# A change to a kernel

A Trainium2 kernel in raw Bass. Each change is traced through the code before it is run; then its result is given, and at the end why.

## The inputs

From the reference program:

~~~python
D_MODEL = 1024
BATCH = 1
SEQ = 256
DEPTH = 2
EPS = 1e-6
GRID_W = 64
D_MIX = D_MODEL
HEAD_DIM = 64
ATT_HEADS = (D_MIX // 2) // HEAD_DIM
ATT_KV_HEADS = 2
ATT_GROUP = ATT_HEADS // ATT_KV_HEADS
ATT_WIDTH = ATT_HEADS * HEAD_DIM
KV_WIDTH = ATT_KV_HEADS * HEAD_DIM
ATT_SCALE = HEAD_DIM ** -0.5
Q_BLOCK = 128
ROPE_THETA = 10000.0
ROPE_AXIS_DIM = HEAD_DIM // 2
HGRN_WIDTH = D_MIX // 4
HGRN_DK = 64
HGRN_DV = 64
HGRN_HEADS = HGRN_WIDTH // HGRN_DV
HGRN_CHUNK = 16
CONV_WIDTH = D_MIX - ATT_WIDTH - HGRN_WIDTH
CONV_KERNEL = 31
CONV_PAD = (CONV_KERNEL - 1) // 2
D_FF = 4 * D_MODEL
IN_COLS = ATT_WIDTH + 2 * KV_WIDTH + 5 * HGRN_WIDTH + 2 * CONV_WIDTH
N_A_LAYERS = DEPTH // 2
N_B_LAYERS = DEPTH - N_A_LAYERS
DN_ALPHA = (2.0 * DEPTH) ** 0.25
DN_BETA = (8.0 * DEPTH) ** -0.25
LN_EPS = 1e-5
HEAD_NORM_EPS = 1e-6
MIX_WIDTH = D_MODEL
MEM_LEN = 256
MEM_HEADS = 4
MEM_HEAD_DIM = D_MODEL // 16
MEM_WIDTH = MEM_HEADS * MEM_HEAD_DIM
GLA_HEADS = 4
GLA_GATE_RANK = 16
def setup_inputs(seed=0):
    out = dict(first_inputs(seed))
    for name, value in second_inputs(seed + 1).items():
        if name != "x":
            out[name + "_2"] = value
    return out
def setup_inputs(seed=0):
    import zlib
    import numpy as np
    out = dict(_drawn_inputs(seed))
    spreads = {}
    factors = {'q_norm': 5.952,
     'k_norm': 6.797,
     'conv_ln_b': 4.442,
     'a_b_gate_2': 8.0,
     'a_norm_g_2': 21.918}
    for name, (base, spread) in spreads.items():
        noise = np.random.default_rng([zlib.crc32(name.encode()), seed]).standard_normal(out[name].shape)
        drawn = base * np.exp(spread * noise) if base else spread * noise
        out[name] = jnp.asarray(drawn.astype(out[name].dtype))
    for name, factor in factors.items():
        out[name] = (out[name] * factor).astype(out[name].dtype)
    return out
~~~

## The kernel

This version passes the check below. Parts that the changes do not touch are left out, as marked.

~~~python
from contextlib import ExitStack
import numpy as np
import concourse.bass as bass
from concourse import mybir
F32 = mybir.dt.float32
BF16 = mybir.dt.bfloat16
F32R = mybir.dt.float32r
I32 = mybir.dt.int32
U32 = mybir.dt.uint32
ALU = mybir.AluOpType
ACT = mybir.ActivationFunctionType
AX = mybir.AxisListType
P = 128
TOK = 256
TT = TOK // P
D = 1024
KT = D // P
DEPTH = 2
HP = 2048
SLOTS = 4
# ... lines 21 to 32 left out
MEM_H = 4
SLOT_H = 6
# ... lines 35 to 42 left out
PAIRS = KEYS // 2
# ... lines 44 to 58 left out
N_IN, N_OUT, N_UP, N_DOWN = 10, 4, 16, 16
N_FIRST = [N_IN + N_OUT + 1 + N_UP + N_DOWN + (1 if l == 0 else 0) for l in range(DEPTH)]
N_MIX2, N_WQ, N_DENSE, N_SHARED = [11, 10], 8, 2 * PAIRS, 6
# ... lines 62 to 65 left out
HP_SECOND = [sum(N_FIRST), HP_SHARED + N_SHARED]
# ... lines 67 to 93 left out
    def mark(self, ins, s=None, n=1):
        s = self.own if s is None else s
        self.count[s.name] = self.count.get(s.name, 0) + n
        ins.then_inc(s, n)
        return self.count[s.name]
    def step(self, ins, s=None):
        s = self.own if s is None else s
        self.eng.wait_ge(s, self.mark(ins, s))
def build(nc, stream, x_in, mem_in, const_in, par_in, lb_in, par2_in, wg2_in, mask_in, lev_in, rows_in, sk_in, out):
    ctx = ExitStack()
    with ctx:
        sems = {}
        def sem(name):
            if name not in sems:
                sems[name] = ctx.enter_context(nc.semaphore(name))
            return sems[name]
# ... lines 110 to 119 left out
        HI = [at(f"hi{i}", [P, HP], F32R) for i in range(SLOTS)]
        LO = [at(f"lo{i}", [P, HP], F32R) for i in range(SLOTS)]
        XH = at("xh", [P, KT, TOK], F32R)
        XL = at("xl", [P, KT, TOK], F32R)
# ... lines 124 to 177 left out
        def flat(t):
            return t.rearrange("p a b -> p (a b)")
# ... lines 180 to 183 left out
        MIX2 = at("mix2", [P, KT, TOK])
# ... lines 185 to 268 left out
        PS = [ctx.enter_context(nc.psum_tensor(f"lin{i}", [P, 512], F32)) for i in range(4)]
        M = [ctx.enter_context(nc.psum_tensor(f"m{i}", [P, 512], F32)) for i in range(4)]
# ... lines 271 to 274 left out
        raw_loaded = [sem(f"raw_loaded{i}") for i in range(SLOTS)]
        bank_free = [sem(f"bank_free{i}") for i in range(4)]
        hi_ready, lo_ready, hp_used = sem("hi_ready"), sem("lo_ready"), sem("hp_used")
# ... lines 278 to 283 left out
        def reads_before(i):
            return sum(read_out[j] for j in range(i % 4, i, 4))
        def evicted(eng, i, it=0):
            eng.wait_ge(bank_free[i % 4], reads_before(i) + 1 + it)
        block = ctx.enter_context(nc.Block())
        @block.sync
        def _(sp):
# ... lines 291 to 296 left out
            with sp.Fori(1, rounds) as g:
                for i in range(SLOTS):
                    sp.wait_ge(lo_ready, g * SLOTS + (i + 1 - SLOTS))
                    sp.dma_start(RAW[:, i, :], stream[g * SLOTS + i]).then_inc(raw_loaded[i], 16)
            for i in range(SLOTS * rounds, N_HP):
                sp.wait_ge(lo_ready, i + 1 - SLOTS)
                sp.dma_start(RAW[:, i % SLOTS, :], stream[i]).then_inc(raw_loaded[i % SLOTS], 16)
# ... lines 304 to 364 left out
        def _(act):
            a = Steps(act, sem("act_step"))
            nxt = [0]
            def hi(i, it=0):
                act.wait_ge(raw_loaded[i % SLOTS], 16 * (i // SLOTS + 1) + it * 16)
                if i >= SLOTS:
                    act.wait_ge(hp_used, i + 1 - SLOTS + it * SLOTS)
                act.activation(HI[i % SLOTS][:], RAW[:, i % SLOTS, :], ACT.Copy).then_inc(hi_ready, 1)
            def hi_to(n):
                while nxt[0] < min(n, N_HP):
                    hi(nxt[0])
                    nxt[0] += 1
# ... lines 377 to 401 left out
            def mem_evict(g):
                i = HP_MEM[g]
                act.wait_ge(hp_used, i + 1)
                act.activation(KVM[g][:], PS[i % 4][:], ACT.Copy).then_inc(bank_free[i % 4], 1)
# ... lines 406 to 408 left out
            for l in range(DEPTH):
# ... lines 410 to 417 left out
                else:
                    hi_to(h0 + 3)
                    act.wait_ge(hp_used, h0)
# ... lines 421 to 435 left out
                for u in range(N_IN):
                    hi_to(h0 + u + 4)
                    i = h0 + u
                    act.wait_ge(hp_used, i + 1)
# ... lines 440 to 451 left out
                    ins.then_inc(bank_free[i % 4], 1)
# ... lines 453 to 474 left out
                def conv_silu(n):
                    if n == 4:
                        act.wait_ge(sem("cvar_done"), l + 1)
                        rstd(XX[:, 1, 0:256], PS[1][:, 256:512], 256, EPS, sem("crs_ready"))
# ... lines 479 to 482 left out
                    elif n == 6:
                        act.wait_ge(sem("mix_ready"), l + 1)
                        a.mark(act.activation(flat(XH[:, 4:8, :]), flat(MIXF[:, 4:8, :]), ACT.Copy), sem("mixh_ready"))
                eight_heads_act(act, a, l, more_diags, conv_silu)
                a.step(act.activation(flat(XH[:, 0:4, :]), flat(MIXF[:, 0:4, :]), ACT.Copy), sem("mixh_ready"))
# ... lines 488 to 496 left out
                hi_to(h1 + 2)
                xh_evict(1 + 2 * l, lambda k: par(l, "norm_mlp", k))
                mem_evict(2 * l)
                hi_to(h1 + 3)
                with act.Fori(0, N_UP // 4) as it:
                    for u in range(4):
                        hi(h1 + u + 3, it)
                        act.wait_ge(hp_used, h1 + u + 1 + it * 4)
                        act.wait_ge(sem("hid_ready"), 16 * l + u + 1 + it * 4)
                        act.activation(RB[:, u % 2, :], PS[(h1 + u) % 4][:], ACT.Relu).then_inc(bank_free[(h1 + u) % 4], 1)
# ... lines 507 to 510 left out
                hi_to(h1 + N_UP + N_DOWN + 2)
            for l in range(DEPTH):
                s0 = HP_SECOND[l]
                act.wait_ge(sem("x_ready"), 2 * l + 1)
                act.wait_ge(hp_used, HP_SHARED if l > 0 else s0)
# ... lines 516 to 518 left out
                hi_to(HP_SHARED + 2 if l > 0 else s0 + 3)
                xh_evict(4 + 2 * l)
                if l > 0:
                    for u in range(N_SHARED):
                        hi_to(HP_SHARED + u + 4)
                        i = HP_SHARED + u
                        act.wait_ge(hp_used, i + 1)
                        b = PS[i % 4]
# ... lines 527 to 530 left out
                        ins.then_inc(bank_free[i % 4], 1)
                def mixing_panel(u):
                    hi_to(s0 + u + 4)
                    i = s0 + u
                    act.wait_ge(hp_used, i + 1)
                    b = PS[i % 4]
                    if l == 0 and u >= 5:
                        t, j = (GV, u - 5) if u < 8 else (GR, u - 8)
                        ins = act.activation(t[:, :, 256 * j:256 * j + 256], b[:].rearrange("p (t n) -> p t n", t=2), ACT.Copy)
                    else:
                        t = (QM if u == 4 else GQ[:, 2 * u:2 * u + 2, :] if u < 2 else GK[:, 2 * u - 4:2 * u - 2, :]) if l == 0 \
                            else QM if u == 0 else QD[:, 2 * u - 2:2 * u, :]
                        ins = act.activation(flat(t[:] if t is QM else t), b[:], ACT.Copy)
                    ins.then_inc(bank_free[i % 4], 1)
                k96 = slice(0, GLA_K)
                if l == 0:
                    for u in range(4):
                        mixing_panel(u)
# ... lines 549 to 555 left out
                    mixing_panel(4)
# ... lines 557 to 561 left out
                    mixing_panel(5)
                else:
                    mixing_panel(0)
                p0 = 6 if l == 0 else 1
                attention_act(act, a, 16 + 4 * l, MEM_H, HEAD ** -0.5, lambda n: MIX2[64 * (n % 2):64 * (n % 2) + 64, 6 + n // 2, :],
                              lambda n: 64 * (n % 2), PM2, PT2,
                              panel=lambda n: mixing_panel(p0 + n))
                p1 = p0 + MEM_H + 1
                def mix_high(a0, a1):
                    a.mark(act.activation(flat(XH[:, a0:a1, :]), flat(MIX2[:, a0:a1, :]), ACT.Copy), sem(f"mix_high{l}"))
                if l == 0:
                    mix_high(6, 8)
                    hi_to(s0 + N_MIX2[l] + 3)
# ... lines 575 to 589 left out
                            a.step(ins)
                    rstd(SMALL[:, 48:56], SMALL[:, 48:56], GLA_V, EPS, sem("grs_ready"))
                    act.wait_ge(sem("got_done"), 1)
                    for kt in range(6):
                        ins = act.activation(XH[:, kt, :], M[kt // 2][:, 256 * (kt % 2):256 * (kt % 2) + 256], ACT.Copy, scale=P2[:, 4 + kt:5 + kt])
# ... lines 595 to 621 stand in the diff
                rstd(SMALL[:, 60:62], SMALL[:, 56:60].rearrange("p (t k) -> p t k", k=2)[:, :, 1], 1, LN_EPS, sem("ln_rstd"))
                def head_scores(h):
                    act.wait_ge(sem("keysc_done"), PH * l + h + 1)
                    a.mark(act.activation(SC[:, :, 2 * h:2 * h + 2, :], M[h % 4][:].rearrange("p (t s k) -> p t s k", t=TT, s=2), ACT.Copy), sem("keysc_ready"))
                act.wait_ge(sem("x_ready"), 2 * l + 2)
                act.dma_start(x_scr, X[:]).then_inc(sem("x_spilled"), 16)
                act.dma_start(SK[:], sk_in[l]).then_inc(sem("keys_loaded"), 16)
                hi_to(w0 + 3)
# ... lines 630 to 632 left out
                for u in range(N_WQ):
                    hi_to(w0 + u + 4)
                    i = w0 + u
                    act.wait_ge(hp_used, i + 1)
                    act.activation(flat(QP[:, 2 * u:2 * u + 2, :]), PS[i % 4][:], ACT.Copy).then_inc(bank_free[i % 4], 1)
# ... lines 638 to 642 left out
                def gelu(s):
                    act.wait_ge(hp_used, d0 + u_at(s) + 1)
                    if s >= AHEAD:
                        act.wait_ge(sem("al_ready"), s00 + s - AHEAD + 1)
                    elif s == TABLE_END:
                        for i in range(2):
                            act.wait_ge(sem(f"table_stored{i}"), 16 * (STORES // 2) * (l + 1))
                    act.activation(H[:, s % AHEAD, :], PS[s % 4][:], ACT.Gelu).then_inc(sem("ge_ready"), 1)
                def act_high(s):
                    act.wait_ge(sem("a_ready"), s00 + s + 1)
                    if s >= 2:
                        act.wait_ge(hp_used, d0 + v_at(s - 2) + 1)
# ... lines 655 to 667 left out
                for s in range(AHEAD):
                    hi_to(d0 + s + 4)
                    for c in range(2):
                        for k in units_at(s, KT * c, KT * c + KT):
# ... lines 672 to 702 left out
                hi_to(d0 + N_DENSE + 2)
                act.wait_ge(sem("ln_var"), 2 * l + 2)
                rstd(SMALL[:, 60:62], SMALL[:, 56:60].rearrange("p (t k) -> p t k", k=2)[:, :, 1], 1, LN_EPS, sem("ln_rstd"))
        def eight_heads_dve(dve, v, l, between):
# ... lines 707 to 748 left out
        def _(dve):
            v = Steps(dve, sem("dve_step"))
            nxt = [0]
            def lo(i, it=0):
                dve.wait_ge(hi_ready, i + 1 + it * 4)
                dve.tensor_tensor(LO[i % SLOTS][:], RAW[:, i % SLOTS, :], HI[i % SLOTS][:].bitcast(F32), ALU.subtract).then_inc(lo_ready, 1)
            def lo_to(n):
                while nxt[0] < min(n, N_HP):
                    lo(nxt[0])
                    nxt[0] += 1
# ... lines 759 to 774 left out
            def residual(h):
                for u in range(4):
# ... lines 777 to 779 left out
                    dve.wait_ge(hp_used, h + 3 + n)
                    xv = X[:, tt, 512 * n:512 * n + 512]
                    dve.tensor_tensor(xv, xv, PS[(h + u) % 4][:], ALU.add).then_inc(bank_free[(h + u) % 4], 1)
# ... lines 783 to 787 left out
            v.step(dve.tensor_tensor(LBS[:, 4:8], LBS[:, 4:8], LBS[:, 8:12], ALU.subtract), sem("lb_shifted"))
# ... lines 789 to 800 left out
            for l in range(DEPTH):
# ... lines 802 to 885 left out
                def mix_low(a, b, n):
                    dve.wait_ge(sem("mixh_ready"), n)
                    v.step(dve.tensor_tensor(flat(XL[:, a:b, :]), flat(MIXF[:, a:b, :]), flat(XH[:, a:b, :].bitcast(F32)), ALU.subtract), sem("mixl_ready"))
                def other_outputs(n):
# ... lines 890 to 897 left out
                    elif n == 2:
                        dve.wait_ge(sem("diag_used"), 2 * CONV_K * (l + 1))
                        for ct in range(2):
                            c = slice(256 * ct, 256 * ct + 256)
                            v.step(dve.tensor_scalar(AC[:, c], PS[1][:, c], par(l, "cb", ct), None, ALU.add), sem("cy0_ready"))
# ... lines 903 to 919 left out
                    elif n == 6:
                        dve.wait_ge(sem("ceg_ready"), l + 1)
                        v.step(dve.tensor_tensor(flat(MIXF[:, 6:8, :]), AC[:], EG[:], ALU.mult), sem("mix_ready"))
                    elif n == 7:
                        mix_low(4, 8, 2 * l + 1)
                lo_to(h0 + N_IN + N_OUT)
                eight_heads_dve(dve, v, l, other_outputs)
                mix_low(0, 4, 2 * l + 2)
                if l == 0:
                    for kp in range(4):
                        dve.wait_ge(sem("memh_ready"), kp + 1)
                        m = slice(2 * kp, 2 * kp + 2)
                        v.mark(dve.tensor_tensor(flat(MEML[:, m, :]), M[kp][:], flat(MEMH[:, m, :].bitcast(F32)), ALU.subtract), sem("meml_ready"))
                residual(h0 + N_IN)
                h1 = h0 + N_IN + N_OUT + 1
                norm_rows(XS2, 2 * l + 2)
                xl_evict(1 + 2 * l, lambda k: par(l, "norm_mlp", k))
                lo_to(h1 + 3)
                with dve.Fori(0, N_UP // 4) as it:
                    for u in range(4):
                        lo(h1 + u + 3, it)
                        dve.wait_ge(bank_free[(h1 + u) % 4], reads_before(h1 + u) + 1 + it)
# ... lines 942 to 945 left out
                        dve.tensor_tensor(flat(HL[:, at_, :]), SQ[:], flat(HH[:, at_, :].bitcast(F32)), ALU.subtract)\
# ... lines 947 to 952 left out
                lo_to(h1 + N_UP + N_DOWN + 2)
                residual(h1 + N_UP + N_DOWN - 4)
            STATS = SMALL[:, 64:112].rearrange("p (t c k) -> p t c k", t=TT, k=6)
            def layer_norm(n, chunks):
# ... lines 957 to 959 left out
                for tt in range(TT):
                    ins = dve.scalar_tensor_tensor(out=X[:, tt, :], in0=X[:, tt, :], scalar=SMALL[:, 56 + 2 * tt:57 + 2 * tt], in1=ROWS[:, 0, :],
                                                   op0=ALU.subtract, op1=ALU.mult)
# ... lines 963 to 984 left out
            for l in range(DEPTH):
                s0 = HP_SECOND[l]
                xl_evict(4 + 2 * l)
                lo_to(HP_SHARED + 2 if l > 0 else s0 + 3)
                if l == 0:
                    lo_to(s0 + 7)
# ... lines 991 to 997 left out
                    v.step(dve.tensor_tensor(flat(LG[k96]), flat(LG[k96]), flat(EXA[k96]), ALU.subtract))
                    v.step(dve.tensor_tensor_scan(flat(B[k96]), flat(SM[k96]), flat(LG[k96]), 0.0, ALU.mult, ALU.add))
                    bc = B[k96].rearrange("p h (n c) -> p (h n) c", c=GLA_C)
                    v.step(dve.tensor_tensor(KE[k96].rearrange("p h (n c) -> p (h n) c", c=GLA_C),
                                             bc[:, :, GLA_C - 1].unsqueeze(2).to_broadcast([GLA_K, 16, GLA_C]), bc, ALU.subtract), sem("cum_ready"))
                    lo_to(s0 + 8)
                    dve.wait_ge(sem("gexp_ready"), 1)
                    v.mark(dve.tensor_tensor(flat(KE[k96]), flat(KE[k96]), flat(GK[k96]), ALU.mult))
                    v.mark(dve.tensor_tensor(flat(KTD[k96]), flat(EXB[k96]), flat(GK[k96]), ALU.mult))
                    v.step(dve.scalar_tensor_tensor(out=flat(QTD[k96]), in0=flat(GQ[k96]), scalar=GLA_K ** -0.5, in1=flat(EXA[k96]),
                                                    op0=ALU.mult, op1=ALU.mult), sem("gqk_ready"))
                p0 = s0 + (6 if l == 0 else 1)
                lo_to(p0 + 3)
# ... lines 1011 to 1017 stand in the diff
                    dve.wait_ge(sem("gatt_done"), 1)
                    cm = cst("causal").unsqueeze(1).to_broadcast([P, 8, GLA_C])
                    v.step(dve.scalar_tensor_tensor(out=ATT[:], in0=cm, scalar=3.0e38, in1=M[0][:].rearrange("p (a c) -> p a c", c=GLA_C),
                                                    op0=ALU.mult, op1=ALU.min))
# ... lines 1022 to 1041 left out
                else:
# ... lines 1043 to 1052 left out
                    def slot_sum(n):
# ... lines 1054 to 1056 left out
                        c = 49 + 2 * (n % 2)
                        o = PD[:, (n // 2) % 2, n % 2, :]
                        v.mark(dve.reciprocal(SMALL[:, 53:54], SMALL[:, c:c + 1]))
                        v.step(dve.tensor_tensor(S3[:, n % 2, 0:256], S3[:, n % 2, 0:256], S3[:, n % 2, 256:512], ALU.add))
                        v.step(dve.tensor_tensor(S3[:, n % 2, 0:256], S3[:, n % 2, 0:256], S3[:, n % 2, 512:768], ALU.add))
# ... lines 1062 to 1073 stand in the diff
                        if kt % 2 == 0:
                            dve.wait_ge(sem("mix_high0"), kt // 2 + 2)
# ... lines 1076 to 1084 stand in the diff
                lo_to(w0)
                for u in range(4):
                    i = s0 + N_MIX2[l] + u
                    n, tt = divmod(u, 2)
                    if u >= 2:
                        lo_to(w0 + u - 1)
                    dve.wait_ge(hp_used, s0 + N_MIX2[l] + 3 + n)
                    xv = X[:, tt, 512 * n:512 * n + 512]
                    dve.scalar_tensor_tensor(out=xv, in0=xv, scalar=DN_ALPHA, in1=PS[i % 4][:], op0=ALU.mult, op1=ALU.add).then_inc(bank_free[i % 4], 1)
# ... lines 1094 to 1098 left out
                lo_to(w0 + 3)
# ... lines 1100 to 1118 left out
                v.step(dve.tensor_tensor(GX[:], BS[:], BS[:, :, 0:1].to_broadcast([P, TT * PH, TOPK]), ALU.subtract), sem("gx_shifted"))
                dve.wait_ge(lo_ready, d0 + POOL_LO)
                nxt[0] = d0 + POOL_LO
                lo_to(d0 + POOL_LO + 1)
# ... lines 1123 to 1128 left out
                v.mark(dve.tensor_tensor(BF[:, 3, :], BF[:, 3, :], BF[:, 1, :], ALU.subtract))
                v.step(dve.scalar_tensor_tensor(out=BF[:, 2, :], in0=BF[:, 2, :], scalar=FULL * TOPK / NARROW - FULL, in1=BF[:, 0, :],
                                                op0=ALU.subtract, op1=ALU.subtract))
                v.step(dve.tensor_tensor(BF[:, 2:4, :], BF[:, 2:4, :], WIDE[:].unsqueeze(1).to_broadcast([P, 2, TT * PH * TOPK]), ALU.mult))
                v.step(dve.tensor_tensor(JF[:].rearrange("p s g k -> p s (g k)"), BF[:, 0:2, :], BF[:, 2:4, :], ALU.add))
                lo_to(d0 + POOL_LO + 2)
                for side in range(2):
# ... lines 1136 to 1139 left out
                    lo_to(d0 + POOL_LO + (3 if side == 0 else 6))
# ... lines 1141 to 1143 left out
                    if side == 0:
                        lo_to(d0 + POOL_LO + 4)
# ... lines 1146 to 1150 left out
                lo_to(d0 + TABLE_AT + 1)
# ... lines 1152 to 1171 left out
                def act_low(s):
                    dve.wait_ge(sem("ah_ready"), s00 + s + 1)
                    dve.tensor_tensor(AL[s % 2][:], H[:, s % AHEAD, :], AH[s % 2][:].bitcast(F32), ALU.subtract).then_inc(sem("al_ready"), 1)
                for s in range(TABLE_AT, TABLE_END):
                    for k in units_at(s, 0, KT):
                        one_hots(k)
                    lo_to(d0 + s + 2)
                    for k in units_at(s, KT, 2 * KT):
                        one_hots(k)
                lo_to(d0 + AHEAD)
# ... lines 1182 to 1195 left out
                lo_to(d0 + N_DENSE + 2)
# ... lines 1197 to 1211 left out
        def _(pool):
# ... lines 1213 to 1222 left out
            for g in range(1, N_MEM):
                if g == 1:
                    pool.wait_ge(hp_used, HP_MEM[1] - 4)
                elif g == 2:
# ... lines 1227 to 1231 left out
            for l in range(DEPTH):
                d0 = HP_DENSE[l]
                w0, s00 = d0 - N_WQ, PAIRS * l
                pool.wait_ge(lo_ready, w0 + 3)
                for i in range(w0 + 3, d0 + POOL_LO):
                    pool.wait_ge(hi_ready, i + 1)
                    pool.tensor_tensor(LO[i % SLOTS][:], RAW[:, i % SLOTS, :], HI[i % SLOTS][:].bitcast(F32), ALU.subtract).then_inc(lo_ready, 1)
# ... lines 1239 to 1246 left out
        def _(pe):
            def warm(n, bank):
                for _ in range(n):
                    pe.matmul(bank[:, 0:256], cst("ident"), CST[:, 0:256], start=True, stop=True)
            def transposes(inst, src, ready, n=0, bank=M[0]):
                warm(n, bank)
# ... lines 1253 to 1259 left out
            def three(out_, ah, al, bh, bl, first, last, **kw):
                pe.matmul(out_, ah, bh, start=first, stop=False, **kw)
                pe.matmul(out_, ah, bl, start=False, stop=False, **kw)
                return pe.matmul(out_, al, bh, start=False, stop=last, **kw)
            def hp_wait(i, it=0, bank=True):
                pe.wait_ge(lo_ready, i + 1 + it * 4)
                if bank and reads_before(i) > 0:
                    pe.wait_ge(bank_free[i % 4], reads_before(i) + it)
            def half(i, modes, it=0, hh=XH, hl=XL, k0=0, first=True, last=True, between=lambda c: None, inst=None):
                hp_wait(i, it, first)
                def operand(start, k):
                    if inst is not None and start and k % 2 == 0:
                        pe.wait_ge(sem("xl_ready"), 4 * inst + k // 2 + 1)
                s, b = i % SLOTS, PS[i % 4]
                wh, wl = (t[s][:].rearrange("p (k n) -> p k n", k=KT) for t in (HI, LO))
                if modes == "rr":
                    for tt in range(TT):
                        for k in range(KT):
                            operand(tt == 0, k)
                            ins = three(b[:, 256 * tt:256 * tt + 256], hh[:, k0 + k, P * tt:P * tt + P], hl[:, k0 + k, P * tt:P * tt + P],
                                        wh[:, k, :], wl[:, k, :], first and k == 0 and (last or tt == 0), last and k == KT - 1, skip_group_check=not (first and last))
                else:
                    for c, mode in enumerate(modes):
                        if c == 1:
                            between(0)
                        n = slice(P * c, P * c + P)
                        if mode == "c":
                            for k in range(KT):
                                operand(c == 0, k)
                                ins = three(b[:, 256 * c:256 * c + 256], wh[:, k, n], wl[:, k, n], hh[:, k, :], hl[:, k, :], k == 0, k == KT - 1)
                        else:
                            for tt in range(TT):
                                for k in range(KT):
                                    ins = three(b[:, 256 * c + P * tt:256 * c + P * tt + P], hh[:, k, P * tt:P * tt + P], hl[:, k, P * tt:P * tt + P],
# ... lines 1294 to 1309 stand in the diff
                    g = g0 + n
                    if n >= 2:
                        pe.wait_ge(sem("exp_ready"), g - 1)
                    for qt in range(2):
                        ins = pe.matmul(M[g % 2][:, 256 * qt:256 * qt + 256], q(n)[:, P * qt:P * qt + P], k(n), start=True, stop=True)
# ... lines 1315 to 1338 left out
            def mem_panel(g):
                pe.wait_ge(*((sem("meml_ready"), 4) if g == 0 else (sem("memt_loaded"), 32 * g)))
                half(HP_MEM[g], "rr" if g % 2 else "cc", hh=MEMH, hl=MEML)
            for l in range(DEPTH):
# ... lines 1343 to 1346 left out
                def products(st):
# ... lines 1348 to 1352 left out
                    last = [None, None]
                    for d in range(2):
                        for ht in range(2):
                            for tt in range(TT):
                                for j in range(2):
                                    o, c = slice(64 * j, 64 * j + 64), 256 * ht
                                    to = M[j][:, 256 * d + P * ht:256 * d + P * ht + P]
                                    if 1 <= st <= LEVELS:
                                        m, t = 1 << (st - 1), slice(c + P * tt, c + P * tt + P)
                                        last[j] = pe.matmul(to[:, 64 * tt:64 * tt + 64].rearrange("p (b m) -> p b m", m=m), KS[o, d, t],
                                                            halves(QS[o, d, t], m)[:, :, 1 - d, :], start=True, stop=True)
                                    elif tt == 0:
                                        key, query = c + P * d, c + P * (d if st == 0 else 1 - d)
                                        kt, qt = (ACC[o, key:key + P], Q[o, query:query + P]) if st == 0 else                                             (KS[o, d, key:key + P], QS[o, d, query:query + P])
                                        last[j] = pe.matmul(to, kt, qt, start=True, stop=True)
                    for ins in last:
                        ins.then_inc(sem("hsc_done"), 1)
                def values(st):
                    pe.wait_ge(sem("hsm_ready"), 2 * (STEPS * l + st + 1))
                    last = [None, None]
                    for d in range(2):
                        for ht in range(2):
                            for tt in range(TT):
                                for j in range(2):
                                    o, c, h = slice(64 * j, 64 * j + 64), 256 * ht, 2 * ht + j
                                    sc = SS[:, st % 2, j, 256 * d + P * ht:256 * d + P * ht + P]
                                    if 1 <= st <= LEVELS:
                                        m = 1 << (st - 1)
                                        last[j] = pe.matmul(halves(M[3][o, c + P * tt:c + P * tt + P], m)[:, :, 1 - d, :], VR[:, tt, 64 * h:64 * h + 64],
                                                            sc[:, 64 * tt:64 * tt + 64].rearrange("p (b m) -> p b m", m=m),
                                                            start=False, stop=False, skip_group_check=True)
                                    elif tt == 0:
                                        query = c + P * (d if st == 0 else 1 - d)
                                        last[j] = pe.matmul(M[3][o, query:query + P], VR[:, d, 64 * h:64 * h + 64], sc, start=(st == 0 and d == 0 and ht == 0),
                                                            stop=(st > LEVELS), skip_group_check=True)
                    for ins in last:
# ... lines 1389 to 1480 left out
                for u in range(N_OUT):
# ... lines 1482 to 1491 left out
                    wide(h0 + N_IN + u, h0 + N_IN, u % 2, XH, XL, 4 - 4 * (u // 2), u < 2, u >= 2)
                h1 = h0 + N_IN + N_OUT + 1
                mem_panel(2 * l)
                transposes(1 + 2 * l, XS2, lambda: pe.wait_ge(sem("rows_ready"), 2 * l + 2), 2)
                with pe.Fori(0, N_UP // 4) as it:
                    for u in range(4):
                        half(h1 + u, "cc", it, inst=2 * l + 1 if u == 0 else None)
                h2 = h1 + N_UP
                for u in range(N_DOWN):
                    pe.wait_ge(sem("hid_ready"), 16 * l + 2 * (u // 2) + 4)
                    wide(h2 + u, h2, u % 2, HH, HL, 4 * (u // 2), u < 2, u >= N_DOWN - 2)
            k96 = slice(0, GLA_K)
            for l in range(DEPTH):
                s0 = HP_SECOND[l]
                transposes(4 + 2 * l, X, lambda: pe.wait_ge(sem("x_ready"), 2 * l + 1), 22 if l > 0 else 0, PS[3])
                warm(5, PS[3])
                if l > 0:
                    for u in range(N_SHARED):
                        half(HP_SHARED + u, "cc" if u < 3 else "rr", inst=6 if u == 0 else None)
                def mixing_panel(u):
                    half(s0 + u, "rr" if l == 0 and u >= 5 else "cc", inst=4 if l == 0 and u == 0 else None)
                if l == 0:
                    for u in range(4):
                        mixing_panel(u)
                    evicted(pe, s0)
# ... lines 1517 to 1521 left out
                    mixing_panel(4)
                    mixing_panel(5)
                    pe.wait_ge(sem("lsig_ready"), 1)
                else:
                    mixing_panel(0)
                    pe.wait_ge(sem("mix_loaded1"), 48)
                evicted(pe, s0 + (4 if l == 0 else 0))
                p0 = 6 if l == 0 else 1
                attention_pe(16 + 4 * l, MEM_H, lambda n: QM[64 * (n % 2):64 * (n % 2) + 64, n // 2, :],
                             lambda n: KVL[64 * (n % 2):64 * (n % 2) + 64, 256 * (n // 2):256 * (n // 2) + 256],
                             lambda n, kt: KVL[:, 512 + 256 * kt + 64 * n:512 + 256 * kt + 64 * n + 64], lambda n: 64 * (n % 2), PM2, PT2,
                             panel=lambda n: mixing_panel(p0 + n))
                p1 = p0 + MEM_H + 1
                pe.wait_ge(sem("o_ready"), 16 + MEM_H * (l + 1))
                if l == 0:
                    for u in range(4):
                        evicted(pe, s0 + N_MIX2[l] - 4 + u)
# ... lines 1539 to 1573 left out
                    warm(11, M[0])
# ... lines 1575 to 1580 left out
                else:
                    def slot_scores(n):
                        if n >= 1:
                            pe.wait_ge(sem("dsc_read"), n)
                        sl, qt = divmod(n, 2)
                        evicted(pe, s0 + 1 + (GROUPS * sl + GROUPS - 1) // 2)
                        for g in range(GROUPS):
                            ins = pe.matmul(M[g // 2][:, 256 * (g % 2):256 * (g % 2) + 256], QD[:, GROUPS * sl + g, P * qt:P * qt + P],
                                            KD[:, sl, :], start=True, stop=True)
# ... lines 1590 to 1599 stand in the diff
                        for kt in range(2):
# ... lines 1601 to 1620 stand in the diff
                transposes(5 + 2 * l, X, lambda: pe.wait_ge(sem("x_ready"), 2 * l + 2), 22 if l > 0 else 12)
                def head_scores(h):
                    evicted(pe, w0 + h)
                    if h >= 4:
                        pe.wait_ge(sem("keysc_ready"), PH * l + h - 3)
# ... lines 1626 to 1631 left out
                for u in range(N_WQ):
                    half(w0 + u, "cc", inst=5 + 2 * l if u == 0 else None)
# ... lines 1634 to 1647 left out
                def expert_in(i, b, ready, it=0, between=lambda q: None):
                    pe.wait_ge(lo_ready, d0 + i + 1 + it * 8)
                    if ready is not None:
                        pe.wait_ge(sem("ge_ready"), ready + it * 4)
                    wh, wl = (t[(d0 + i) % SLOTS][:].rearrange("p (k n) -> p k n", k=KT) for t in (HI, LO))
                    for c in range(2):
                        n = slice(P * c, P * c + P)
                        for k in range(KT):
                            between(KT * c + k)
                            ins = three(b[:, 256 * c:256 * c + 256], wh[:, k, n], wl[:, k, n], XH[:, k, :], XL[:, k, :], k == 0, k == KT - 1)
                    ins.then_inc(hp_used, 1)
                def expert_out(i, s, it=0, per=8):
                    pe.wait_ge(lo_ready, d0 + i + 1 + it * per)
                    pe.wait_ge(sem("al_ready"), s00 + s + 1 + it * 4)
                    vh, vl = (t[(d0 + i) % SLOTS][:].rearrange("p (b n) -> p b n", b=2) for t in (HI, LO))
                    for bi in range(2):
                        for tt in range(TT):
                            for n in range(2):
                                c = slice(512 * n, 512 * n + 512)
                                m = slice(256 * bi + P * tt, 256 * bi + P * tt + P)
                                ins = three(M[2 * tt + n][:], AH[s % 2][:, m], AL[s % 2][:, m], vh[:, bi, c], vl[:, bi, c], False, False, skip_group_check=True)
                    ins.then_inc(hp_used, 1)
                for s in range(AHEAD):
# ... lines 1671 to 1673 left out
                    expert_in(s, PS[s % 4], s00 + s - 3 if s >= 4 else None, between=units)
# ... lines 1675 to 1684 left out
                for n in range(4):
                    for j in range(4):
                        pe.matmul(M[n][:, P * j:P * j + P], cst("zero"), cst("zero"), start=(j == 0), stop=False, skip_group_check=True)
                with pe.Fori(0, (PAIRS - AHEAD) // 4) as it:
                    for j in range(4):
                        expert_out(AHEAD + 2 * j, j, it)
                        expert_in(AHEAD + 2 * j + 1, PS[j], s00 + AHEAD + j - 3, it)
# ... lines 1692 to 1694 left out
                for n in range(4):
                    ins = pe.matmul(M[n][:, 0:P], cst("zero"), cst("zero"), start=False, stop=True, skip_group_check=True)
                ins.then_inc(sem("f_done"), 1)
def _half_panels(w):
    n = w.shape[1]
    return w.reshape(KT, P, n // 256, 256).transpose(2, 1, 0, 3).reshape(n // 256, P, HP)
# ... lines 1701 to 1821 left out
~~~

## The check

Each version is built for the chip and then run in the instruction-level simulator with its race detector on. The run must end, and the outputs must be finite and agree with the reference within bounds. A version can fail by a data race, a semaphore race, a deadlock, NaN or inf, wrong values, a read of memory that it has not written, or a refusal by the build. The simulator fills memory that was never written with NaN and refuses most reads of bytes that still belong to an earlier tile. The race detector takes semaphore waits and drains, with what follows from them, as order. Queue order serves between TensorE's matmuls and transposes, except in the row-tile case below; on another engine it does not order a compute instruction's write after an earlier compute instruction's read, whatever the distance. It also counts as data races, when nothing orders them, two engines on one PSUM bank and 32-partition quadrant, reads included; two matmuls from different row tiles of one tiling mode into one bank and quadrant; and two Pool instructions in which different Q7 cores both read or both write the same 16 partitions, the cores being counted from each operand's start partition. A wait on an engine's compute instruction covers its earlier compute instructions. Most reads of SBUF or PSUM bytes last written under another tensor's name are refused, padding included.

## Change 1, to the kernel above

~~~diff
--- before.py
+++ after.py
@@ -595,27 +595,33 @@
                         if kt % 2 == 1:
                             a.mark(ins, sem("mix_high0"))
                 else:
-                    def slot_out(sl):
+                    def slot_turned(sl):
                         act.wait_ge(sem("dpt_done"), sl + 1)
                         a.mark(act.activation(flat(PTD[:]), M[2][:], ACT.Copy), sem("dpt_ready"))
+                    def slot_out(sl):
                         if p1 + sl < N_MIX2[l]:
                             mixing_panel(p1 + sl)
+                        if sl == SLOT_H - 3:
+                            mix_high(0, 3)
+                        elif sl == SLOT_H - 2:
+                            hi_to(s0 + N_MIX2[l] + N_OUT)
+                            mix_high(6, 8)
                         act.wait_ge(sem("dpv_done"), sl + 1)
                         a.mark(act.activation(MIX2[:, sl, :], M[3][:, 0:256], ACT.Copy), sem("do_ready"))
+                        if sl >= SLOT_H - 3:
+                            act.wait_ge(sem("do_ready"), sl + 1)
+                            mix_high(sl, sl + 1)
                     for n in range(2 * SLOT_H):
+                        if n >= 3 and n % 2 == 1:
+                            slot_turned(n // 2 - 1)
                         act.wait_ge(sem("dnb_ready"), n + 1)
                         c = 48 + 2 * (n % 2)
                         a.mark(act.activation(S3[:, n % 2, :], S3[:, n % 2, :], ACT.Exp, scale=KEYS ** -0.5, bias=SMALL[:, c:c + 1],
                                               accum_out=SMALL[:, c + 1:c + 2]), sem("dexp_ready"))
                         if n >= 3 and n % 2 == 1:
                             slot_out(n // 2 - 1)
-                    act.wait_ge(sem("do_ready"), SLOT_H - 1)
-                    mix_high(0, SLOT_H - 1)
-                    mix_high(6, 8)
+                    slot_turned(SLOT_H - 1)
                     slot_out(SLOT_H - 1)
-                    act.wait_ge(sem("do_ready"), SLOT_H)
-                    mix_high(SLOT_H - 1, SLOT_H)
-                    hi_to(s0 + N_MIX2[l] + 3)
                 w0 = s0 + N_MIX2[l] + N_OUT2[l]
                 hi_to(w0 + 3)
                 act.wait_ge(sem("ln_var"), 2 * l + 1)
@@ -1011,7 +1017,7 @@
                 attention_dve(dve, v, 16 + 4 * l, MEM_H, HEAD ** -0.5, PM2, between=lambda n: lo_to(p0 + 4 + n))
                 def mix_low(a, b, n):
                     dve.wait_ge(sem(f"mix_high{l}"), n)
-                    v.mark(dve.tensor_tensor(flat(XL[:, a:b, :]), flat(MIX2[:, a:b, :]), flat(XH[:, a:b, :].bitcast(F32)), ALU.subtract))
+                    v.mark(dve.tensor_tensor(flat(XL[:, a:b, :]), flat(MIX2[:, a:b, :]), flat(XH[:, a:b, :].bitcast(F32)), ALU.subtract), sem(f"mix_low{l}"))
                 if l == 0:
                     lo_to(s0 + N_MIX2[l])
                     mix_low(6, 8, 1)
@@ -1062,12 +1068,17 @@
                         v.step(dve.tensor_scalar(o, S3[:, n % 2, 0:256], SMALL[:, 53:54], None, ALU.mult), sem("dsm_ready"))
                     lo_to(s0 + 9)
                     slot_max(0)
+                    o = s0 + N_MIX2[l]
+                    weights = {4: o, 6: o + 1, 8: o + 2, 10: o + 3, 11: o + N_OUT}
                     for n in range(2 * SLOT_H):
-                        if n == 4:
-                            lo_to(s0 + N_MIX2[l])
+                        if n == 9:
+                            mix_low(0, 3, 1)
+                            mix_low(3, 4, 2)
                         if n + 1 < 2 * SLOT_H:
                             slot_max(n + 1)
                         slot_sum(n)
+                        if n in weights:
+                            lo_to(weights[n])
                 lo_to(s0 + N_MIX2[l] + 3)
                 if l == 0:
                     for kt in range(6):
@@ -1076,9 +1087,9 @@
                         v.mark(dve.scalar_tensor_tensor(out=XL[:, kt, :], in0=M[kt // 2][:, 256 * (kt % 2):256 * (kt % 2) + 256], scalar=P2[:, 4 + kt:5 + kt],
                                                         in1=XH[:, kt, :].bitcast(F32), op0=ALU.mult, op1=ALU.subtract))
                 else:
-                    mix_low(0, SLOT_H - 1, 1)
-                    mix_low(6, 8, 2)
-                    mix_low(SLOT_H - 1, SLOT_H, 3)
+                    mix_low(6, 8, 3)
+                    mix_low(4, 5, 4)
+                    mix_low(5, 6, 5)
                 dve.wait_ge(sem("dve_step"), v.count["dve_step"])
                 v.step(dve.memset(SMALL[:, 46:47], 0.0), sem("mix2l_ready"))
                 w0 = s0 + N_MIX2[l] + N_OUT2[l]
@@ -1294,16 +1305,18 @@
                                                 wh[:, k, n], wl[:, k, n], k == 0, k == KT - 1)
                 ins.then_inc(hp_used, 1)
                 between(1)
-            def wide(i, i0, n, hh, hl, k0, first, last):
+            def wide(i, i0, n, hh, hl, k0, first, last, low={}):
                 pe.wait_ge(lo_ready, i + 1)
                 wh, wl = (t[i % SLOTS][:].rearrange("p (k n) -> p k n", k=KT // 2) for t in (HI, LO))
                 for tt in range(TT):
                     j = i0 + 2 * n + tt
                     if first and reads_before(j) > 0:
                         pe.wait_ge(bank_free[j % 4], reads_before(j))
-                    for k in range(KT // 2):
+                    for k in (2, 3, 0, 1):
+                        if k in low and tt == 0:
+                            pe.wait_ge(sem("mix_low1"), low[k])
                         ins = three(PS[j % 4][:], hh[:, k0 + k, P * tt:P * tt + P], hl[:, k0 + k, P * tt:P * tt + P], wh[:, k, :], wl[:, k, :],
-                                    first and k == 0, last and k == KT // 2 - 1, skip_group_check=True)
+                                    first and k == 2, last and k == 1, skip_group_check=True)
                 ins.then_inc(hp_used, 1)
             def attention_pe(g0, heads, q, k, val, part, PM=PM, PT=PT, panel=lambda n: None):
                 def scores(n):
@@ -1590,10 +1603,7 @@
                         ins.then_inc(sem("dsc_done"), 1)
                     slot_scores(0)
                     slot_scores(1)
-                    for sl in range(SLOT_H):
-                        if sl + 1 < SLOT_H:
-                            slot_scores(2 * sl + 2)
-                            slot_scores(2 * sl + 3)
+                    def slot_turns(sl):
                         pe.wait_ge(sem("dsm_ready"), 2 * sl + 2)
                         if sl >= 1:
                             pe.wait_ge(sem("dpt_ready"), sl)
@@ -1601,20 +1611,51 @@
                             for qt in range(2):
                                 ins = pe.transpose(M[2][:, 256 * kt + P * qt:256 * kt + P * qt + P], PD[:, sl % 2, qt, P * kt:P * kt + P], cst("ident"))
                         ins.then_inc(sem("dpt_done"), 1)
-                        if p1 + sl < N_MIX2[l]:
-                            mixing_panel(p1 + sl)
+                    def slot_values(sl):
                         pe.wait_ge(sem("dpt_ready"), sl + 1)
                         if sl >= 1:
                             pe.wait_ge(sem("do_ready"), sl)
                         for kt in range(2):
                             ins = pe.matmul(M[3][:, 0:256], VD[:, kt, P * sl:P * sl + P], PTD[:, kt, :], start=(kt == 0), stop=(kt == 1))
                         ins.then_inc(sem("dpv_done"), 1)
+                    def out_half(u, tt):
+                        o = s0 + N_MIX2[l]
+                        pe.wait_ge(sem("mix_low1"), 2)
+                        pe.wait_ge(lo_ready, o + u + 1)
+                        j = o + 2 * u + tt
+                        if reads_before(j) > 0:
+                            pe.wait_ge(bank_free[j % 4], reads_before(j))
+                        wh, wl = (t[(o + u) % SLOTS][:].rearrange("p (k n) -> p k n", k=KT // 2) for t in (HI, LO))
+                        for k in range(KT // 2):
+                            ins = three(PS[j % 4][:], XH[:, k, P * tt:P * tt + P], XL[:, k, P * tt:P * tt + P], wh[:, k, :], wl[:, k, :],
+                                        k == 0, False, skip_group_check=True)
+                        if tt == 1:
+                            ins.then_inc(hp_used, 1)
+                    for sl in range(SLOT_H - 2):
+                        slot_scores(2 * sl + 2)
+                        def second(c):
+                            if c == 0:
+                                slot_scores(2 * sl + 3)
+                                slot_turns(sl)
+                        half(s0 + p1 + sl, "cc", between=second)
+                        slot_values(sl)
+                    slot_scores(2 * SLOT_H - 2)
+                    out_half(0, 0)
+                    slot_scores(2 * SLOT_H - 1)
+                    slot_turns(SLOT_H - 2)
+                    out_half(0, 1)
+                    slot_values(SLOT_H - 2)
+                    out_half(1, 0)
+                    slot_turns(SLOT_H - 1)
+                    out_half(1, 1)
+                    slot_values(SLOT_H - 1)
                     pe.wait_ge(sem("do_ready"), SLOT_H)
                     pe.wait_ge(sem("dsc_read"), 2 * SLOT_H)
-                warm(7, M[3])
-                pe.wait_ge(sem("mix2l_ready"), l + 1)
-                for u in range(N_OUT):
-                    wide(s0 + N_MIX2[l] + u, s0 + N_MIX2[l], u % 2, XH, XL, 4 * (u // 2), u < 2, u >= 2)
+                if l == 0:
+                    warm(7, M[3])
+                    pe.wait_ge(sem("mix2l_ready"), 1)
+                for u in range(2 * l, N_OUT):
+                    wide(s0 + N_MIX2[l] + u, s0 + N_MIX2[l], u % 2, XH, XL, 4 * (u // 2), u < 2, u >= 2, {2: 3, 0: 4, 1: 5} if l > 0 and u == 2 else {})
                 w0 = s0 + N_MIX2[l] + N_OUT2[l]
                 if l == 0:
                     mem_panel(3)
~~~

### Trace

1. Hunks in order.
 - ACT: `slot_out` splits into `slot_turned` (M[2] to PTD) and `slot_out` (panel, `mix_high`, MIX2 write). `mix_high` into XH now runs in pieces inside the loop.
 - DVE `mix_low`: its mark moves from `dve_step` to `mix_low{l}`.
 - DVE loop: `lo_to` follows a `weights` table, and `mix_low(0, 3, 1)` and `mix_low(3, 4, 2)` run at n == 9.
 - DVE tail: three pieces with counts 3, 4, 5.
 - PE `wide`: k order (2, 3, 0, 1), start and stop moved, new `low` waits.
 - PE slot loop: scores and turns go inside `half`; `out_half` starts the output panels early in PS; `warm` and the `mix2l_ready` wait remain for l == 0 only.

2. Sizes. `p1` = 1+4+1 = 6 for l = 1 and N_MIX2 = 10, so slots 0..3 carry panels s0+6..s0+9. `o` = s0+10. QD takes panels 1..9, two groups each, so 18 groups over 6 slots: GROUPS = 3. Scores use M[0] and M[1], turns M[2], values M[3].

3. `mix_high1` counts. ACT marks (0,3)→1, (3,4)→2 in slot 3; (6,8)→3, (4,5)→4 in slot 4; (5,6)→5 in slot 5. DVE waits 1, 2, 3, 4, 5 on the same ranges. `mix_low1` then reaches 2 for tiles 0..3, 3 for 6..7, 4 for tile 4 and 5 for tile 5. `out_half` waits 2, and `{2: 3, 0: 4, 1: 5}` with k0 = 4 meets tiles 6, 4, 5; k = 3 (tile 7) follows k = 2. Each matches.

4. Does the new k order in `wide` break accumulation? The start flag is on `first and k == 2`, the first k issued; the stop is on k == 1, the last. For l = 1, panels 2 and 3 have first False and add onto `out_half`, whose start is at its k == 0 on the same banks: j = o+2u+tt against i0+2n+tt, identical. The other callers wait once for the whole four-tile block where printed (`hid_ready`). The left-out output-loop waits at 1482 to 1491 are not judged.

5. Weights on DVE. lo(s0+9) after n = 4 needs hi from `mixing_panel(6)` at ACT n = 3; s0+10 needs panel 7 (n = 5); s0+11 panel 8 (n = 7); s0+12 panel 9 (n = 9); s0+13 needs `hi_to(s0 + N_MIX2[l] + N_OUT)` at n = 11, whose hp_used is s0+10. The first four precede the consuming DVE trip and the last falls in it, without a cycle.

6. Is there a deadlock around n = 9? DVE stops at `mix_low(0, 3, 1)`. ACT has turned slot 3 (turns(3) needs dsm_ready 8, done) and run exp(9) (slot_max(9) ran at DVE n = 8). It then waits hp_used s0+10, which half(s0+9) supplies from data already present; values(3) needs dpt_ready 4 and do_ready 3, both issued. Then scores(10) needs dsc_read 10 and eviction of s0+9. For n = 11, turns(4) needs dsm_ready 10, and exp(11) follows `slot_turned(4)`. turns(5) needs slot_sum(11), which needs exp(11). It proceeds.

7. Is XH overwritten while panels still read it? Panel 9 is the last reader. `mix_high(0, 3)` follows `mixing_panel(9)`, which waits hp_used s0+10, so all mixing panels are complete. XL follows by the `mix_high1` wait. PTD: `slot_turned(sl)` waits for turns(sl), issued after values(sl-1), and that wait covers it. PD: slot_sum(2sl) waits an exp issued after dpt_done sl-1. Closed.

8. PS banks for `out_half`: j = o..o+3 reuse the banks of panels 6..9, and each waits `bank_free` at `reads_before(j)`. Closed by that line.

9. The l = 0 mark change: `mix_low(6, 8, 1)` no longer counts on `dve_step`, but `mix2l_ready` is raised by a later DVE memset, and a wait on it covers earlier DVE work.

10. The removed `act.wait_ge(sem("do_ready"), SLOT_H - 1)` stood before the first `mix_high`. The new `mix_high(0, 3)` reads MIX2[:, 0:3]. ACT itself writes those tiles with `a.mark(act.activation(MIX2[:, sl, :], M[3][:, 0:256], ACT.Copy), sem("do_ready"))`, a mark without a wait. In slot 2 the branch `if sl >= SLOT_H - 3` is false (2 < 3), so no `do_ready` wait follows the write of tile 2 at n = 7.

11. Which ACT wait could order tile 2 before `mix_high(0, 3)` at n = 9?
 - dnb_ready 9 and 10: slot_max(8) and slot_max(9), placed before slot_sum(7) and slot_sum(8). The newest exp the printed code has awaited by then is exp(7), before `slot_out(2)`.
 - dpt_done 4: turns(3) waits dsm_ready 8 (exp(7)) and dpt_ready 3, both before the tile 2 write.
 - hp_used s0+10: half(s0+9) follows scores(8), whose `evicted` concerns s0+8, evicted before the tile 2 write within the same `slot_out(2)`. Its lo_ready s0+10 is older still.
 - raw_loaded for s0+12: its DMA waits only lo_ready s0+9.
 - values(3) waits do_ready 3, but ACT awaits its dpv_done 4 after `mix_high(0, 3)`.
 None covers do_ready 3. Lines 1043 to 1052 of slot_max are left out; no printed line makes slot_max(9) wait for exp(8).

12. Tiles 0 and 1: values(2) waits do_ready 2, and ACT waited dpv_done 3 at n = 7, so they are ordered. `mix_high(6, 8)` follows the do_ready 4 wait. Tiles 3, 4, 5 have their own waits. Only tile 2 is open.

13. Does the ACT queue itself close it? Several activations lie between, and in practice the write has probably landed. The check takes semaphore waits and drains as order, with queue order serving between TensorE's matmuls and transposes, except in the row-tile case. The Trainium skill's VectorE page says a same-engine read after write is treated as needing a semaphore, with stale reads measured, though one intervening op removed those on DVE. For ACT at this distance it gives no guarantee.

14. Weighing: counts, banks, slots and progress all close. The open place is the ACT write of MIX2[:, 2, :] against the ACT read in `mix_high(0, 3)`, the same on every schedule. The forecast is a data race; the doubt is whether the detector takes in-order ACT execution across the intervening activations as order.

Verdict before the run: it fails with a data race (chance of passing: 33 in 100).

### Result

The version failed with a data race.

~~~text
RaceCondition: Single-core race (core 0)
READ(mix2_107) without proper synchronization with prior op WRITE(mix2_107) which is Activation instruction #1021, but this READ is only synchronized with Activation instructions through #1020.
Prior Instruction I-2644 : ACT Activation wait:S[dpv_done]>=3 out=[dt.float32@mix2_107_set+512:[[2048, 128], [1, 256]]] in=[dt.float32@m3_set:[[512, 128], [1, 256]], 0, 1, 0] func=ActivationFunctionType.Copy  update:S[do_ready]++1
Current Instruction I-2656 : ACT Activation out=[dt.float32r@xh_58_set:[[2048, 128], [1, 768]]] in=[dt.float32@mix2_107_set:[[2048, 128], [1, 768]], 0, 1, 0] func=ActivationFunctionType.Copy  update:S[mix_high1]++1
~~~

## Trying a fix

Steps 10 and 11 found it: I-2644, awaiting `dpv_done` 3, is the tile 2 write; I-2656 is `mix_high(0, 3)`, whose 768 columns include it. Synchronization stops at Activation #1020, one short of #1021. A `do_ready` wait for 3 before that read must supply the order.

~~~diff
--- before.py
+++ after.py
@@ -603,4 +603,5 @@
                             mixing_panel(p1 + sl)
                         if sl == SLOT_H - 3:
+                            act.wait_ge(sem("do_ready"), sl)
                             mix_high(0, 3)
                         elif sl == SLOT_H - 2:
~~~

At `sl` = 3 the three earlier marks make `do_ready` 3, so the wait covers the writes of tiles 0 to 2, and DVE inherits that order through `mix_high1`. Those marks precede the wait and PE has already issued values(2), so no cycle arises. Tiles 3 to 5 have own waits, and `mix_high(6, 8)` follows `do_ready` 4. The remaining risk is a second race, hidden until now, in the early `out_half` reads or left-out lines. Chance of passing: 86 in 100.

The patched version passed the check.

The run confirms that the added `do_ready` wait removes the reported race and that no second fault hid behind it in the check; the patched version was not run on a chip. The patch cures the fault and keeps the whole change. It gives up only ACT's freedom to start `mix_high(0, 3)` before its own tile 2 copy has completed.

## Why change 1 failed

The deciding rule comes from the check and the message: order on an engine other than TensorE needs a semaphore wait or a drain. Before the change, `act.wait_ge(sem("do_ready"), SLOT_H - 1)` stood ahead of the first `mix_high` of the l = 1 branch. For a chip it is unclear: the VectorE page measured stale same-engine reads that one intervening DVE op removed, and the ACT case at this distance was not run.

The trace in hindsight. The forecast was right, and steps 10 and 11 decided it. The result settles step 14's doubt: ACT queue order across intervening activations is not taken as order. It also bears out step 11 on the left-out `slot_max` lines, which added no order that covers tile 2. Step 4 left the output-loop waits that are not printed unjudged, and the patched version shows no fault there in the check.

To carry over. When a read is moved earlier on an engine other than TensorE, check that a semaphore wait or a drain orders every write of that same engine whose bytes it reads, including the last tile just below a conditional wait's bound. The tiles need no wait each: a wait on one write covers the engine's earlier ones, and the order may also come through another engine, as it did for tiles 0 and 1.
